# A change to a kernel

A Trainium2 kernel in Tile. Each change is traced through the code before it is run; then its result is given, and at the end why.

## The inputs

From the reference program:

~~~python
D_MODEL = 1024
BATCH = 1
SEQ = 128
DEPTH = 2
DEC_BATCH = 1
DEC_SEQ = 512
PAST_LEN = 128
GRID_W = 64
HEAD_DIM = 64
EPS = 1e-6
NA_HEADS = 8
NA_WIDTH = NA_HEADS * HEAD_DIM
NA_KR = 8
NA_KC = 16
GLA_HEADS = 4
GLA_DK = 64
GLA_DV = 128
GLA_KW = GLA_HEADS * GLA_DK
GLA_VW = GLA_HEADS * GLA_DV
GLA_RANK = 16
GLA_GATE_NORM = 16.0
GLA_CHUNK = 64
GQA_HEADS = 16
GQA_KV_HEADS = 4
GQA_GROUP = GQA_HEADS // GQA_KV_HEADS
C_QW = GQA_HEADS * HEAD_DIM
C_KW = GQA_KV_HEADS * HEAD_DIM
C_IN = C_QW + 2 * C_KW
ROPE_THETA = 10000.0
ROPE_AXIS_DIM = HEAD_DIM // 2
Q_BLOCK = 128
D_FF = 2816
CONV_W = 3
N_AB = (DEPTH + 1) // 2
N_C = DEPTH // 2
AB_IN = 3 * NA_WIDTH + 2 * GLA_KW + 2 * GLA_VW + 2 * GLA_RANK
AB_OUT = NA_WIDTH + GLA_VW
kernel_name = "hybrid_na_gla_gqa_prefix_dit_step"
~~~

The reference program's inputs, by name, type and shape:

~~~text
x_prompt: float32 [1, 128, 1024]
x_sample: float32 [1, 512, 1024]
cache_na_k: float32 [1, 1, 8, 128, 64]
cache_na_v: float32 [1, 1, 8, 128, 64]
state_gla_fwd: float32 [1, 1, 4, 64, 128]
state_gla_bwd: float32 [1, 1, 4, 64, 128]
cache_gqa_k: float32 [1, 1, 4, 128, 64]
cache_gqa_v: float32 [1, 1, 4, 128, 64]
c: float32 [1, 1024]
c_ctx: float32 [1024]
ada_w: float32 [2, 1024, 6144]
ada_b: float32 [2, 6144]
norm_mix_g: float32 [2, 1024]
norm_ffn_g: float32 [2, 1024]
ab_w_in: float32 [1, 1024, 3104]
ab_w_out: float32 [1, 1024, 1024]
na_rpb: float32 [1, 8, 15, 31]
gla_w2_fwd: float32 [1, 16, 256]
gla_b2_fwd: float32 [1, 256]
gla_w2_bwd: float32 [1, 16, 256]
gla_b2_bwd: float32 [1, 256]
gla_norm_g: float32 [1, 512]
gqa_w_in: float32 [1, 1024, 1536]
gqa_w_out: float32 [1, 1024, 1024]
gqa_q_norm_g: float32 [1, 64]
gqa_k_norm_g: float32 [1, 64]
ffn_w_up: float32 [2, 1024, 5632]
ffn_conv_w: float32 [2, 3, 5632]
ffn_conv_b: float32 [2, 5632]
ffn_w_down: float32 [2, 2816, 1024]
final_norm_g: float32 [1024]
~~~

## The kernel

This version passes the check below. Parts that the changes do not touch are left out, as marked.

~~~python
# ... lines 1 to 3 stand in the diff
from concourse import mybir
from concourse._compat import with_exitstack
F32 = mybir.dt.float32
F32R = mybir.dt.float32r
I32 = mybir.dt.int32
AF = mybir.ActivationFunctionType
ALU = mybir.AluOpType
AX = mybir.AxisListType
P = 128
D = 1024
KD = 8
LAT = 512
CTX = 128
NT = LAT + CTX
HN = NT // 2
W1 = 644
NF = 22
EPS = 1e-6
# ... lines 22 to 24 left out
def kernel_body(ctx: ExitStack, tc: tile.TileContext, a: dict, o: dict):
    nc = tc.nc
    PSUM = bass.MemoryType.PSUM
    cp = ctx.enter_context(tc.tile_pool(name="cp", bufs=1))
    wp = ctx.enter_context(tc.tile_pool(name="wp", bufs=3))
    sp = ctx.enter_context(tc.tile_pool(name="sp", bufs=2))
    hp = ctx.enter_context(tc.tile_pool(name="hp", bufs=KD))
    xp = ctx.enter_context(tc.tile_pool(name="xp", bufs=KD))
    np_ = ctx.enter_context(tc.tile_pool(name="np", bufs=3))
    ps2 = ctx.enter_context(tc.tile_pool(name="ps2", bufs=2, space=PSUM))
    ps1 = ctx.enter_context(tc.tile_pool(name="ps1", bufs=2, space=PSUM))
    phase = [None]
    def T(name, tag, dt=F32, n=NT, bufs=None):
        return phase[0].tile([P, n], dt, tag=tag, name=name, bufs=bufs)
    def N(name, dt=F32):
        return np_.tile([P, NT], dt, tag="n", name=name)
    def X(name):
        return xp.tile([P, NT], F32, tag="x", name=name)
    def HL():
        return hp.tile([P, NT], F32R, tag="hh", name="hh"), hp.tile([P, NT], F32R, tag="hl", name="hl")
    def PS(name):
        return ps2.tile([P, 2, 512], F32, tag="ps", name=name)
    def P1(name, tag="p1"):
        return ps1.tile([P, 512], F32, tag=tag, name=name, bufs=2 if tag == "p1" else 1)
# ... lines 49 to 56 left out
    def halves(t):
        return t[:, 0:NT].rearrange("p (h n) -> p h n", h=2)
# ... lines 59 to 70 left out
    one1 = cp.tile([P, P], F32, tag="one1", name="one1")
# ... lines 72 to 74 left out
    ones128 = cp.tile([P, 2], F32, tag="ones128", name="ones128")
# ... lines 76 to 80 left out
    glag = const("glag", [P, 4])
# ... lines 82 to 85 left out
    mask32 = const("mask32", [P, len(LEVELS), 32])
    def split(hi, lo, src, eng=None):
# ... lines 88 to 93 stand in the diff
        return nc.gpsimd if every and turn[0] % every == 0 else nc.vector
    stage_ = ["begin"]
    def load(src, n=1024):
        w = wp.tile([P, 1024], F32, tag="ws", name="ws", bufs=NWS)
        nc.sync.dma_start(w[:, 0:n], src)
        return w[:, 0:n]
    def weights(src, n=1024, m=128, raw=None):
        w = load(src, n) if raw is None else raw
        pieces = []
# ... lines 103 to 109 stand in the diff
            return [x[:, j:j + m] for x in pieces[i]]
        return part
    def step(ps, w, k, hh, hl, h, start, stop):
        whi, wlo = w(k)
        s = slice(h * HN, h * HN + HN)
# ... lines 115 to 121 stand in the diff
        def half(hs):
            for cs in TOG[bool(make)][hs[-1]]:
                for q, k in enumerate(order):
                    yield [lambda c=c, h=h: step(ps[c, h], ws[c], k, *H[k], h, q == 0, q == len(order) - 1) for h in hs for c in cs]
                for h in hs:
                    for c in cs:
                        done(c, h, ps[c, h])
# ... lines 129 to 134 left out
        steps(half((1,)))
    def steps(gen, at=None, insert=None):
        with ExitStack() as behind:
            n = 0
# ... lines 139 to 149 stand in the diff
        def half(h):
            for c, w in enumerate(ws):
                ps = P1("mm")[:, 0:HN]
                for q, k in enumerate(order):
                    yield [lambda: step(ps, w, k, *H[k], h, q == 0, q == len(order) - 1)]
# ... lines 155 to 162 stand in the diff
            w = weights(src, n)
            banks = Banks(kinds[c % len(kinds)])
            for h in range(2):
                ps = banks(h)
                for q, k in enumerate(order):
                    step(ps, w, k, *H[k], h, q == 0, q == len(order) - 1)
                    yield
                with tc.high_priority(offset=EVAC):
                    done(first + c, h, ps)
                yield
    def run(gen):
        for _ in gen:
            pass
# ... lines 176 to 178 left out
        def add(self, gen):
            self.queue.append(gen)
        def first(self, gen):
            self.queue.insert(0, gen)
        def some(self, n, m=0):
# ... lines 184 to 197 left out
        def until(self, gen):
            while gen in self.queue:
                self.some(1)
# ... lines 201 to 203 left out
    mod = {}
    def spread_modulation(w, g, name):
        n = len(g)
        ps = P1("ada", name)
# ... lines 208 to 210 left out
        row = sp.tile([P, 256], F32, tag="adarow", name="adarow")[:, 0:128 * n]
        nc.scalar.copy(row, ps[:, 0:128 * n])
        pt = ps[:, 256:260]
        for i in range(n):
            nc.tensor.matmul(pt[:, 2 * i:2 * i + 2], row[:, 128 * i:128 * i + 128], sel, start=True, stop=True)
        return pt
# ... lines 217 to 227 stand in the diff
            n = VECTORS.index((l, g))
            acc = sp.tile([P, KD, 2, 2], F32, tag="adacc", name="adacc", bufs=2)
            for k in range(KD):
                for j in range(2):
                    w = T("wa", "wa", n=512, bufs=NWA)
# ... lines 233 to 246 left out
    def first_modulation(k, w):
        pt = spread_modulation(w, (0, 1), "p1")
        m = cp.tile([P, 2, 2], F32, tag=f"fm{k}", name=f"fm{k}")
        nc.vector.tensor_tensor(m, pt[:, 0:4].rearrange("p (g v) -> p g v", g=2), adab[:, 0, 0:2, k:k + 1].to_broadcast([P, 2, 2]), ALU.add)
        s = cp.tile([P, 2], F32, tag=f"fs{k}", name=f"fs{k}")
        nc.vector.tensor_scalar(s, m[:, 1, :], 1.0, normg[:, 0, k:k + 1], ALU.add, ALU.mult)
        return lambda v, k: s[:, v:v + 1], lambda v, k: m[:, 0, v:v + 1]
    def inv_rms(dst, src, n):
        x = sp.tile([P, 40], F32, tag="nx", name="nx", bufs=3)[:, 0:n]
        nc.vector.tensor_scalar_add(x, src, EPS)
        inv_root(dst, x, n)
    def inv_root(dst, x, n, rows=P, vector=True):
# ... lines 259 to 280 left out
    def diagonal(d, r, n):
        eye = ident[0:n, 0:n].rearrange("p (o i) -> p o i", o=1).to_broadcast([n, 5, n])
        nc.vector.tensor_tensor(d.rearrange("p (j i) -> p j i", j=5), eye, r.to_broadcast([n, 5, n]), ALU.mult)
    def spread(out_halves, r, rows):
        d = N("diag")
        diagonal(d[:, 0:NT], r, P)
        for h in range(2):
            nc.tensor.matmul(out_halves[rows, h, 0:HN], one1[:, rows], d[:, h * HN:(h + 1) * HN], start=True, stop=True)
    HALF = (slice(0, HN), slice(HN, NT))
    SEGS = (((0, HN, 0),), ((HN, LAT, 0), (LAT, NT, 1)))
    class Norm:
        def __init__(self, xs, whole=False):
            self.xs, self.acc, self.sums = xs, N("acc"), {}
            self.early = KD if whole else KD - 1
        def add(self, k, hs):
            s = slice(HN * hs[0], HN * hs[-1] + HN)
            dst = self.acc if k == 0 else np_.tile([P, NT], F32, tag="nq", name="sq", bufs=2)
            nc.scalar.activation(dst[:, s], self.xs[k][:, s], AF.Square)
            if 0 < k < self.early:
                nc.vector.tensor_tensor(self.acc[:, s], self.acc[:, s], dst[:, s], ALU.add)
            if k == KD - 1:
                for h in hs:
                    self.sums[h] = (self.acc, dst)[:KD + 1 - self.early]
        def squares(self, tiles, h):
            n, rows = 2 * len(tiles), tiles[0].stop - tiles[0].start
            x = sp.tile([P, 40], F32, tag="nx", name="nx", bufs=3)[0:rows, 0:n]
# ... lines 307 to 317 left out
        def rstd(self, hs, vector):
            n = 5 * len(hs)
            x = self.squares([slice(HN * hs[0] + 64 * j, HN * hs[0] + 64 * j + 64) for j in range(n)], hs[0])
            r = sp.tile([P, 10, 2], F32, tag="r", name="r")[0:64, 0:n]
            inv_root(r.rearrange("p a b -> p (a b)"), x, 2 * n, 64, vector)
            def spreader(i, h):
                d = np_.tile([64, HN], F32, tag="nd", name="diag", bufs=1)
                diagonal(d, r[:, 5 * i:5 * i + 5, 0:1], 64)
                def spread():
                    spread.out = P1("rstd", ("mm", "po")[h])[:, 0:HN]
# ... lines 328 to 333 stand in the diff
        segs = [(slice(b, e), slice(b - HN * h, e - HN * h), v) for b, e, v in SEGS[h]]
# ... lines 335 to 344 stand in the diff
            with tc.manual_schedule(engines=MANUAL):
                todo = []
                for k in range(KD):
# ... lines 348 to 354 stand in the diff
                for m in todo:
                    run(m)
        def spread():
            ins = rs[1]()
            rs[1] = rs[1].out
            return ins
        make.spread = spread
        return H, make
    def residual(x, ps, h, gate, m, old=None):
        old = x if old is None else old
        for b, e, v in SEGS[h]:
            nc.vector.scalar_tensor_tensor(x[:, b:e], ps[:, b - HN * h:e - HN * h], gate[:, v, m:m + 1], old[:, b:e], ALU.mult, ALU.add)
    def into_norm(xs, gate, begin, srcs, H, n=1024, olds=None, final=False):
        norm = Norm(xs)
        def done(m, h, ps):
            if h == 0 and xs[m] is None:
                xs[m] = X("x")
            residual(xs[m], ps, h, gate, m, olds and olds[m])
            if m < first and h == 1:
# ... lines 374 to 380 stand in the diff
        G = {}
        groups = ((0, 8), (8, 15), (15, 22))
        def conv(dst, u, c):
            nc.vector.tensor_scalar(dst[:, 0:641], u[:, 1:642], cw[:, l, c, 1:2], cw[:, l, c, 3:4], ALU.mult, ALU.add)
            nc.vector.scalar_tensor_tensor(dst[:, 0:641], u[:, 0:641], cw[:, l, c, 0:1], dst[:, 0:641], ALU.mult, ALU.add)
            nc.vector.scalar_tensor_tensor(dst[:, 0:641], u[:, 2:643], cw[:, l, c, 2:3], dst[:, 0:641], ALU.mult, ALU.add)
        us = {}
        def up_done(c, h, ps):
# ... lines 389 to 401 left out
            v, g = (T(n, "cv", n=W1, bufs=4) for n in ("val", "gate"))
            conv(v, us[c - 1], j)
            conv(g, us[c], NF + j)
            nc.scalar.activation(g[:, 0:641], g[:, 0:641], AF.Silu)
# ... lines 406 to 427 stand in the diff
        H, make = modulator(xs, rs, mods)
        together(srcs[0:3], H, up_done, make)
        up(3, 16)
        for gi in (1, 2):
# ... lines 432 to 443 stand in the diff
                slot = T("v", tag, n=512, bufs=bufs)
            vs.append(slot[:, n * (t % per):n * (t % per) + n])
        for c in range(n // 256):
            ws = [weights(src[c, q], 1024, 256) for q in range(2)]
            for t in range(5):
                ps = P1("tm", ("mm", "po")[t % 2])[:, 0:256]
                s = slice(128 * t, 128 * t + 128)
                for k in range(KD):
# ... lines 452 to 456 left out
                    if k % 2:
                        yield
                dst = vs[t][:, 256 * c:256 * c + 256]
                if t % 2:
# ... lines 461 to 466 stand in the diff
        for e in range(2):
            q = T("q", tag, F32R, bufs=bufs)
            ph, pl = slice(64 * e, 64 * e + 64), slice(64 - 64 * e, 128 - 64 * e)
            nc.scalar.copy(q[ph], x[ph])
            nc.vector.tensor_tensor(q[pl], x[ph], q[ph], ALU.subtract)
            qs.append(q)
        return qs
    def by_blocks(x, h, ps):
        grid = x[:, 0:LAT].rearrange("p (b r i) -> p r b i", b=4, r=8)
# ... lines 476 to 481 left out
    def C(name, dt=F32):
        return T(name, "c", dt, bufs=NC0)
    def layer0(H, raws):
        fill = Fill()
        fill.defer = D0
        stash = {}
        kg, qg = [], []
        def kq_done(c, h, ps):
            if h == 0:
                stash[c] = C("kqg")
                (kg if c < 2 else qg).append(stash[c])
            if c < 2:
                nc.scalar.copy(stash[c][:, HALF[h]], ps)
# ... lines 495 to 500 stand in the diff
        nc.vector.memset(zero[:, 0:256], 0.0)
        lrs = []
        for c in range(2):
            t = C("lrs", F32R)[:, 0:512].rearrange("p (k m) -> p k m", m=P)
# ... lines 505 to 509 left out
        ps = PS("lr")
        for k in range(KD):
            for y in H[k]:
                for h in range(2):
                    nc.tensor.matmul(ps[:, h, 0:HN], lrs[k // 4][:, k % 4, :], y[:, h * HN:(h + 1) * HN],
# ... lines 515 to 521 stand in the diff
                rg.append(X("rg"))
            nc.scalar.copy(rg[c][:, HALF[h]], ps)
        outs = [None] * 4
        heads = {}
        def qk_done(c, h, ps):
# ... lines 527 to 536 left out
            _, kk, l = heads[m]
            for e, k in enumerate(kk):
                ph, pl = slice(64 * e, 64 * e + 64), slice(64 - 64 * e, 128 - 64 * e)
                nc.scalar.copy(k[ph, HALF[h]], ps[ph])
                nc.vector.tensor_tensor(l[ph, HALF[h]], ps[ph], k[ph, HALF[h]], ALU.subtract)
                nc.vector.tensor_copy(k[pl, HALF[h]], k[ph, HALF[h]])
            if h == 1:
                kx = sp.tile([P, CTX], F32, tag="kx", name="kx")
                nc.scalar.copy(kx, ps[:, 192:320])
# ... lines 546 to 558 stand in the diff
        mins, logs, cum = {}, {}, {}
        keys = [(m, d) for m in range(2) for d in range(2)]
        for m, d in keys:
            ps = PS("gate")
# ... lines 563 to 573 left out
        for key in keys:
# ... lines 575 to 582 left out
            fill.some(RG2)
        with tc.issue_after(last.ins):
            S, OT, att = {}, {}, {}
# ... lines 586 to 591 stand in the diff
                    if SALL:
                        fill.some(0, 99)
                    gla_states(m, kg[m], cum[m, 0], cum[m, 1], vg, S, fill)
                elif kind == "o":
                    last = gla_out(m, qg[m], cum[m, 0], cum[m, 1], vg, att, S, OT, fill)
# ... lines 597 to 600 left out
        fill.until(g_va)
        with tc.issue_after(last):
            for t in rg:
# ... lines 604 to 618 stand in the diff
        for c in range(2):
            kc, x, y = N("kc")[:, 0:512], C("kch", F32R)[:, 0:512], C("kcl", F32R)[:, 0:512]
            nc.sync.dma_start(kc, a["na_kc"][:, 4 * c:4 * c + 4, :].rearrange("p h t -> p (h t)"))
# ... lines 622 to 644 stand in the diff
    def col_pairs():
        return ((0, slice(0, 64)), (1, slice(64, 128)))
    def expo(dst, src):
        return nc.scalar.activation(dst, src, AF.Exp, scale=1.0 / 16.0)
    def gla_scores(m, k, q, F, G, fill):
# ... lines 650 to 666 left out
        for li, h in enumerate(LEVELS):
            A, B = (k, q) if h == 0 else level(h)
# ... lines 669 to 687 left out
        res = {}
# ... lines 689 to 747 left out
    def gla_out(m, q, F, G, vg, att, S, OT, fill):
# ... lines 749 to 754 left out
        for e, pe in col_pairs():
            h = 2 * m + e
            ps = PS("go")
            for t in range(5):
# ... lines 759 to 761 left out
                if t < 4:
                    nc.tensor.matmul(dst, S[m, 0][pe, t, :], qd[0][pe, s], start=False, stop=False)
                    nc.tensor.matmul(dst, S[m, 1][pe, 3 - t, :], qd[1][pe, s], start=False, stop=True)
            fill.some(ROUT)
            x = X("got")
            nc.scalar.copy(x[:, 0:512], ps[:, 0, :])
# ... lines 768 to 802 stand in the diff
                        with tc.issue_after(fill.after):
# ... lines 804 to 809 stand in the diff
            u["p"] = p = view()
            nc.vector.tensor_reduce(mx[:, 0:n], s, axis, ALU.max, negate=True)
            if scale is not None:
                nc.vector.tensor_tensor(mx[:, 0:n], mx[:, 0:n], scale, ALU.mult)
            for i in range(n):
                kw = {} if scale is None else {"scale": scale[:, i:i + 1]}
                dst, src = (p[i], s[:, i]) if n > 1 else (halves(p[0]), s)
                nc.scalar.activation(dst, src, AF.Exp, bias=mx[:, i:i + 1], accum_out=sm[:, i:i + 1], **kw)
            u["sm"] = sm
        def norm():
            sm = u["sm"]
# ... lines 821 to 827 stand in the diff
        units = []
        def unit(bp, e, mates):
            u = {}
# ... lines 831 to 837 stand in the diff
                    b = 2 * bp + i
                    c0 = (0, 8, 24, 32)[b]
                    qv = q[e][:, 128 * b:128 * b + 128]
                    kv = lambda t: t[:, 0:LAT].rearrange("p (r c) -> p r c", c=64)[:, :, c0:c0 + 32]
# ... lines 842 to 850 stand in the diff
                    for t in range(3):
                        nc.tensor.transpose(u["pt"][i][:, 128 * t:128 * t + 128], u["p"][i][:, 128 * t:128 * t + 128], ident)
            def gather():
                u["x"] = [T("napx", "napx", n=512, bufs=4) for _ in range(2)]
# ... lines 855 to 908 left out
    class OutProjection:
        def __init__(self, src, first, gate):
            self.src, self.first, self.gate = src, first, gate
        def half(self, f, outs):
            parts = {}
            for k in range(4):
                parts[k] = HL()
                split(*parts[k], outs[f + k], (nc.vector, nc.gpsimd)[OPOOL])
            return parts, [self.src[m][:, 128 * f:128 * f + 512] for m in range(KD)]
        def begin(self, outs, xs):
            parts, srcs = self.half(self.first, outs)
            return products(srcs, parts, lambda m, h, ps: residual(xs[m], ps, h, self.gate, m), (("mm", "mm"),), 512)
# ... lines 921 to 927 stand in the diff
        fill = Fill()
        cosT, sinT = (T(n, "rope", n=512, bufs=2) for n in ("cosT", "sinT"))
        nc.sync.dma_start(cosT[:, 0:LAT], a["rope"][0])
        nc.sync.dma_start(sinT[:, 0:LAT], a["rope"][1])
        rq = T("rq", "rq", n=100, bufs=1).rearrange("p (c n) -> p c n", c=10)
        stash = {}
        def head_pair(c, h, ps, gain):
# ... lines 935 to 942 left out
            for t in range(5):
                for g in range(0, P, 32):
                    nc.tensor.matmul(st[g:g + 32, 2 * t:2 * t + 2], sq[:, 128 * t + g:128 * t + g + 32], blk64, start=True, stop=True)
            r = rq[:, c]
# ... lines 947 to 953 stand in the diff
            return x, r
        KK, KL, KX, KXL = [], [], [], []
        kx = N("gkx")[:, 0:512].rearrange("p (h t) -> p h t", h=4)
        kxh, kxl = (T(n, "gkx", F32R, n=512, bufs=2).rearrange("p (h t) -> p h t", h=4) for n in ("gxh", "gxl"))
        nc.sync.dma_start(kx, a["gqa_kc"])
        def k_done(c, h, ps):
# ... lines 960 to 963 left out
            rs = PS("krs")
            for e in range(2):
                spread(rs, r.rearrange("p (t c) -> p t c", c=2)[:, :, e:e + 1], slice(64 * e, 64 * e + 64))
            nc.vector.tensor_tensor(halves(x), halves(x), rs[:, :, 0:HN], ALU.mult)
            nc.gpsimd.dma_start(o["gqa_k"][c], x[:, LAT:NT])
            for e in range(2):
                h = 2 * c + e
# ... lines 971 to 983 stand in the diff
                KXL.append(xl)
        qs = []
# ... lines 986 to 992 left out
        first = {}
# ... lines 994 to 1002 left out
        vc = T("gvc", "gvc", n=256, bufs=1)
        nc.sync.dma_start(vc, a["gqa_vc"])
        vs = v[0:4] + [vc]
        outs = []
        outs = []
# ... lines 1008 to 1054 left out
        fill.defer = D2
        proj = OutProjection(a["w_gqao"], 0, mod[1, 2])
        ys = []
        def first_half():
            ys.extend(X("x") if i < 4 else T("x", "gt", bufs=5) for i in range(KD))
            gen = proj.begin(outs, ys)
            for i in range(KD):
                nc.sync.dma_start(ys[i], spill[i])
            yield from gen
# ... lines 1064 to 1079 stand in the diff
            x = X("x")
            nc.sync.dma_start(x, src[k])
            xs.append(x)
        return xs
    def scoped(name, fn):
        stage_[0] = name
        with tc.tile_pool(name=name, bufs=NV2) as phase[0]:
# ... lines 1087 to 1092 stand in the diff
            norm.add(k, (0, 1))
        rs = norm.rstd((0, 1), True)
        for r in rs:
            r()
        rs = [r.out for r in rs]
        H = {k: HL() for k in range(KD)}
        ws = []
        for k in range(KD):
# ... lines 1101 to 1118 stand in the diff
        gain = lambda k: normg[:, 4, k:k + 1]
        xg = [hp.tile([P, NT], F32, tag="hh", name="xg") for _ in range(KD)]
        ys = [hp.tile([P, NT], F32, tag="hl", name="ya") for _ in range(KD)]
# ... lines 1122 to 1157 left out
    xs, rs = scoped("mix0", lambda: layer0(H, raws))
    rs = scoped("ffn0", lambda: conv_ffn(0, xs, rs, norm_scale(0, 4, 1), VECTORS[3:]))
    xs, rs = scoped("mix1", mix1)
# ... lines 1161 to 1167 stand in the diff
D0 = 0
D1 = 30
# ... lines 1170 to 1176 left out
RFIN = 4
# ... lines 1178 to 1180 left out
ORDER = ("a0", "s0", "a1", "o0", "q0", "s1", "o1")
GQAFILL = ((), (), ((1, 2),), ((1, 3),), ((1, 4),), ((1, 5),), (), ())
# ... lines 1183 to 1189 stand in the diff
AT1 = 14
RG3 = 1
# ... lines 1192 to 1196 left out
NC0 = 16
AHEAD = 300
# ... lines 1199 to 1205 stand in the diff
    ar = {k: np.asarray(v) for k, v in i.items()}
    def fm(v):
        return v.reshape(-1, P).T
# ... lines 1209 to 1256 left out
    bias = np.full((8, P, 3, 256), -1e30, f)
    for n, (b, c0) in enumerate(((0, 0), (1, 8), (3, 32))):
        qc, kc = 16 * b + qi, c0 + kj
        cs = np.clip(qc - 8, 0, 48)
# ... lines 1261 to 1274 left out
    row, col = (t // 64).astype(f), (t % 64).astype(f)
# ... lines 1276 to 1303 left out
~~~

## The check

Each version is built for the chip and then run in the instruction-level simulator with its race detector on. The run must end, and the outputs must be finite and agree with the reference within bounds. A version can fail by a data race, a semaphore race, a deadlock, NaN or inf, wrong values, a read of memory that it has not written, or a refusal by the build. The simulator fills memory that was never written with NaN and refuses most reads of bytes that still belong to an earlier tile. Tile gives a tile its slot at its first write; tiles of one tag take their slots in the order in which the code first writes them, while other ready work may be reordered; a deadlock over slots is found when the kernel is built.

## Change 1, to the kernel above

~~~diff
--- before.py
+++ after.py
@@ -1,3 +1,4 @@
+import itertools
 from contextlib import ExitStack
 import concourse.bass as bass
 import concourse.tile as tile
@@ -88,6 +89,7 @@
         nc.scalar.copy(hi, src)
         (eng or nc.vector).tensor_tensor(lo, src, hi, ALU.subtract)
     turn = [0]
+    barrier = []
     def helper():
         turn[0] += 1
         every = WPOOL.get(stage_[0], 0)
@@ -103,7 +105,10 @@
         for b in range(0, n, 512):
             e = min(b + 512, n)
             hi, lo = (wp.tile([P, 512], F32R, tag=t, name=t, bufs=2 * NWH) for t in ("wh", "wl"))
-            split(hi[:, 0:e - b], lo[:, 0:e - b], w[:, b:e], helper())
+            with ExitStack() as behind:
+                for ins in barrier:
+                    behind.enter_context(tc.issue_after(ins))
+                split(hi[:, 0:e - b], lo[:, 0:e - b], w[:, b:e], helper())
             pieces.append((hi, lo))
         def part(k):
             i, j = divmod(k * m, 512)
@@ -115,7 +120,12 @@
         for (x, y, st, sp_) in ((wlo, hh, start, False), (whi, hl, False, False), (whi, hh, False, stop)):
             nc.tensor.matmul(ps, x, y[:, s], start=st, stop=sp_)
     def together(srcs, H, done, make=None, raws=None, n=1024):
-        ws = [weights(src, n, raw=r) for src, r in zip(srcs, raws or [None] * 3)]
+        ws = []
+        for src, r in zip(srcs, raws or [None] * 3):
+            if raws and len(ws) == 2:
+                barrier[:] = [marks[0, BK], marks[1, BK]]
+            ws.append(weights(src, n, raw=r))
+        barrier.clear()
         a, b = PS("mm"), PS("mm")
         ps = {(c, h): (a, b)[h][:, c, 0:HN] if c < 2 else P1("mm")[:, 0:HN] for c in range(3) for h in range(2)}
         order = list(H)
@@ -139,11 +149,13 @@
             for fs in gen:
                 for f in fs:
                     if n == at:
-                        behind.enter_context(tc.issue_after(insert().ins))
+                        ins = insert().ins
+                        behind.enter_context(tc.issue_after(ins))
                     f()
                     n += 1
             if at is not None and n <= at:
-                insert()
+                ins = insert().ins
+        return ins if at is not None else None
     def finish(srcs, H, done, norm, n=1024, first=0, final=False):
         ws = [weights(src, n) for src in srcs]
         order = list(H)
@@ -155,8 +167,13 @@
                 done(first + c, h, ps)
         steps(half(0))
         r0, = norm.rstd((0,), NV[0])
-        steps(half(1), AT0[n != 512], r0)
-        return r0.out, norm if final else norm.rstd((1,), NV[1])[0]
+        ins = steps(half(1), AT0[n != 512], r0)
+        if final:
+            return r0.out, norm
+        with ExitStack() as behind:
+            if SSA:
+                behind.enter_context(tc.issue_after(ins))
+            return r0.out, norm.rstd((1,), NV[1])[0]
     def products(srcs, H, done, kinds=(("mm", "mm"),), n=1024, first=0):
         order = list(H)
         for c, src in enumerate(srcs):
@@ -217,11 +234,11 @@
     def new_mod(l, g):
         m = mod[l, g] = cp.tile([P, 2, KD], F32, tag=f"mod{l}{g}", name=f"mod{l}{g}")
         return m
-    def modulations(todo, tag):
+    def modulations(todo, room):
         cs = {}
         for v in range(2):
             for j in range(2):
-                cs[v, j] = b = T("sb", tag, n=512, bufs=4)
+                cs[v, j] = b = room()[:, 0:512]
                 nc.sync.dma_start(b, a["crow"][:, D * v + 512 * j:D * v + 512 * j + 512].to_broadcast([P, 512]))
                 nc.scalar.activation(b, b, AF.Silu)
         for l, g in todo:
@@ -328,6 +345,7 @@
                     return nc.tensor.matmul(spread.out, one1[0:64, :], d, start=True, stop=True)
                 return spread
             return [spreader(i, h) for i, h in enumerate(hs)]
+    marks = {}
     def modulate(H, k, t, x, r, h, mods):
         A, B = mods
         hi, lo = H[k]
@@ -335,10 +353,16 @@
         for s, w, v in segs:
             nc.vector.scalar_tensor_tensor(t[:, w], x[:, s], A(v, k), r[:, w], ALU.mult, ALU.mult)
         for s, w, v in segs:
-            nc.scalar.activation(hi[:, s], t[:, w], AF.Identity, bias=B(v, k))
+            marks[0, k] = nc.scalar.activation(hi[:, s], t[:, w], AF.Identity, bias=B(v, k)).ins
+        if k in (PKB if stage_[0] == "begin" else PK)[h]:
+            for s, w, v in segs:
+                nc.scalar.activation(t[:, w], t[:, w], AF.Identity, bias=B(v, k))
+            s, w = slice(HN * h, HN * h + HN), slice(0, HN)
+            nc.gpsimd.tensor_tensor(lo[:, s], t[:, w], hi[:, s], ALU.subtract)
+            return
         yield
         for s, w, v in segs:
-            nc.vector.scalar_tensor_tensor(lo[:, s], t[:, w], B(v, k), hi[:, s], ALU.add, ALU.subtract)
+            marks[1, k] = nc.vector.scalar_tensor_tensor(lo[:, s], t[:, w], B(v, k), hi[:, s], ALU.add, ALU.subtract).ins
     def modulator(xs, rs, mods):
         H = {k: HL() for k in range(KD)}
         def make(h):
@@ -348,7 +372,7 @@
                     if k % 2 == 0:
                         t = N("h")
                     m = modulate(H, k, t[:, HN * (k % 2):HN * (k % 2) + HN], xs[k], rs[h], h, mods)
-                    next(m)
+                    next(m, None)
                     todo.append(m)
                     if len(todo) > MLAG:
                         run(todo.pop(0))
@@ -374,7 +398,7 @@
                 norm.add(m, (0, 1))
             elif m >= first:
                 norm.add(m, (h,))
-        first = KD - (6 if n == 512 else 3)
+        first = KD - (FIN if n == 512 else 3)
         begin(done)
         return list(finish(srcs[first:], H, done, norm, n, first, final))
     def conv_ffn(l, xs, rs, mods, todo=(), final=False):
@@ -406,22 +430,30 @@
             hi, lo = T("ghi", "gh", F32R, bufs=NG), T("glo", "gl", F32R, bufs=NG)
             p = us[c - 1][:, 0:NT]
             nc.vector.tensor_tensor(p[:, 0:512], v[:, 0:512], g[:, 0:512], ALU.mult)
-            nc.vector.tensor_tensor(p[:, 512:640], v[:, 513:641], g[:, 513:641], ALU.mult)
+            last = nc.vector.tensor_tensor(p[:, 512:640], v[:, 513:641], g[:, 513:641], ALU.mult)
+            if SPACE:
+                paced[0] = last.ins
             split(hi, lo, p)
             G[j] = (hi, lo)
         kinds = ("ps", ("mm", "po"), "ps", ("p1", "p1"))
         srcs = [a["wu"][l, j + NF * g] for j in range(NF) for g in range(2)]
-        side = modulations(todo, "sb") if todo else iter(())
+        side = modulations(todo, lambda: T("sb", "sb", n=512, bufs=4)) if todo else iter(())
         gate = lambda: mod[l, 5]
-        def beside(done):
+        paced = [None]
+        def beside(done, rate):
+            owed = [0.0]
             def both(c, h, ps):
                 done(c, h, ps)
-                if h == 1:
-                    next(side, None)
-                    next(side, None)
+                owed[0] += rate / 2
+                while owed[0] >= 1:
+                    owed[0] -= 1
+                    with ExitStack() as behind:
+                        if paced[0] is not None:
+                            behind.enter_context(tc.issue_after(paced[0]))
+                        next(side, None)
             return both
         def up(c0, c1):
-            run(products(srcs[c0:c1], H, beside(up_done), kinds, first=c0))
+            run(products(srcs[c0:c1], H, beside(up_done, SUP), kinds, first=c0))
         def parts(gi):
             f0, f1 = groups[gi]
             return [a["wd"][l, m, :, f0 * 128:f1 * 128] for m in range(KD)], {j - f0: G[j] for j in range(f0, f1)}, (f1 - f0) * 128
@@ -432,12 +464,12 @@
             f0, f1 = groups[gi]
             up(2 * f0, 2 * f0 + 4)
             ws, g, n = parts(gi - 1)
-            run(products(ws, g, beside(lambda m, h, ps: residual(xs[m], ps, h, gate(), m)), kinds, n))
+            run(products(ws, g, beside(lambda m, h, ps: residual(xs[m], ps, h, gate(), m), SDN), kinds, n))
             up(2 * f0 + 4, 2 * f1)
         ws, g, n = parts(2)
         run(side)
         return into_norm(xs, gate(), lambda done: run(products(ws[0:KD - 3], g, done, kinds, n)), ws, g, n, final=final)
-    def tokens_major(src, n, H, vs, tag, bufs=None):
+    def tokens_major(src, n, H, vs, tag, bufs=None, out=None):
         per = 512 // n
         for t in range(5):
             if t % per == 0:
@@ -461,6 +493,8 @@
                     nc.vector.tensor_copy(dst, ps)
                 else:
                     nc.scalar.copy(dst, ps)
+                if out is not None and t < 4 and c == n // 256 - 1:
+                    nc.sync.dma_start(out[s, :], vs[t])
                 yield
     def stack_q(x, tag, bufs):
         qs = []
@@ -495,6 +529,7 @@
             else:
                 nc.scalar.mul(stash[c][:, HALF[h]], ps, 0.125)
         together([a["w_ab"][c] for c in range(3)], H, kq_done, raws=raws)
+        barrier[:] = [marks[0, 7], marks[1, 7]]
         wl_ = C("lrw")[:, 0:256].rearrange("p (k m) -> p k m", m=32)
         nc.sync.dma_start(wl_, a["w_lr"])
         zero = C("lrz")
@@ -515,7 +550,14 @@
                                      start=(k == 0 and y is H[k][0]), stop=(k == KD - 1 and y is H[k][1]))
         lr = C("lr")
         nc.vector.tensor_copy(halves(lr)[0:64], ps[0:64, :, 0:HN])
-        run(products([a["w_ab"][3]], H, kq_done, (("p1", "p1"),), first=3))
+        side = modulations(VECTORS[0:3], lambda: T("sb", "napx", n=512, bufs=4))
+        if SIDE == 0:
+            next(side)
+        q1 = products([a["w_ab"][3]], H, kq_done, (("p1", "p1"),), first=3)
+        if Q1 == 0:
+            run(q1)
+        if SIDE == 1:
+            next(side)
         vg, va, rg = [], [], []
         def rg_done(c, h, ps):
             if h == 0:
@@ -546,13 +588,18 @@
                 nc.gpsimd.dma_start(o["na_k"][m], kx)
         def qk(m):
             return products([a["w_ab"][4 + m], a["w_ab"][8 + m]], H, qk_done, first=2 * m)
+        if Q1 == 1:
+            fill.add(q1)
         g_vg = tokens_major(a["w_vg"], 512, H, vg, "v2")
         fill.add(g_vg)
         fill.add(products([a["w_ab"][12 + m] for m in range(4)], H, rg_done, (("mm", "po"),)))
-        g_va = tokens_major(a["w_va"], 512, H, va, "v2")
+        if Q1 == 2:
+            fill.add(q1)
+        g_va = tokens_major(a["w_va"], 512, H, va, "v2", out=values)
         fill.add(g_va)
         nxt = qk(0)
-        fill.aside.append(modulations(VECTORS[0:3], "napx"))
+        barrier.clear()
+        fill.aside.append(side)
         gscan = N("gscan")
         nc.gpsimd.memset(gscan, 1.0)
         nc.gpsimd.memset(gscan.rearrange("p (c t) -> p c t", t=128)[:, :, 0:1], 0.0)
@@ -586,6 +633,8 @@
             def piece(kind, m):
                 nonlocal last
                 if kind == "a":
+                    if m:
+                        fill.until(q1)
                     att.update(gla_scores(m, kg[m], qg[m], cum[m, 0], cum[m, 1], fill))
                 elif kind == "s":
                     fill.until(g_vg)
@@ -604,15 +653,12 @@
                 last = nc.scalar.activation(t, t, AF.Silu)
         nc.gpsimd.dma_start(o["na_v"], va[4][:, 0:512])
         vw = {}
-        for b in range(4):
-            c0 = (0, 8, 24, 32)[b]
-            for t in range(2):
-                v = T("vw", "v2", n=512)
-                for r in range(4):
-                    row = 4 * t + r
-                    p0 = (row % 2) * 64 + c0
-                    nc.sync.dma_start(v[32 * r:32 * r + 32, :], va[row // 2][p0:p0 + 32, :])
-                vw[b, t] = v
+        grid = values.rearrange("(r c) n -> r c n", c=64)
+        for t in range(2):
+            for b in range(4):
+                c0 = (0, 8, 24, 32)[b]
+                v = vw[b, t] = T("vw", "v2", n=512)
+                nc.sync.dma_start(v, grid[4 * t:4 * t + 4, c0:c0 + 32, :])
         vc = T("vc", "v2", n=512)
         nc.sync.dma_start(vc, a["na_vc"])
         kch, kcl = [], []
@@ -622,23 +668,37 @@
             split(x, y, kc)
             kch.append(x.rearrange("p (h t) -> p h t", h=4))
             kcl.append(y.rearrange("p (h t) -> p h t", h=4))
-        late = gla_finish(OT, rg, fill)
+        late = []
+        g_late = gla_finish(OT, rg, late)
+        if LATE == 0:
+            run(g_late)
+        else:
+            fill.add(g_late)
         with tc.issue_after(last.ins):
             fill.until(nxt)
             fill.defer = D1
-            for m in range(4):
-                nxt = qk(m + 1) if m < 3 else None
-                if nxt:
-                    fill.first(nxt)
-                else:
-                    proj = OutProjection(a["w_abo"], 4, mod[0, 2])
-                    xs = load_x(a["xT"])
-                    fill.add(proj.begin([None] * 4 + late, xs))
-                q, kk, l = heads.pop(m)
-                outs[m] = C("nao")
-                pipeline(na_units(m, q, kk, l, kch, kcl, vw, vc, va[4], outs[m]), fill, RNA)
-                fill.until(nxt)
+            xs, proj = [], OutProjection(a["w_abo"], 4, mod[0, 2])
+            def first_half():
+                with tc.issue_after(fill.after):
+                    gen = proj.begin([None] * 4 + late, xs)
+                yield from gen
+            def units():
+                for m in range(4):
+                    nxt = qk(m + 1) if m < 3 else None
+                    if nxt:
+                        fill.first(nxt)
+                    else:
+                        fill.until(g_late)
+                        xs.extend(load_x(a["xT"]))
+                        fill.add(first_half())
+                    q, kk, l = heads.pop(m)
+                    outs[m] = C("nao")
+                    yield from na_units(m, q, kk, l, kch, kcl, vw, vc, va[4], outs[m])
+                    fill.until(nxt)
+            pipeline(units(), fill, RNA)
             fill.all()
+        if WEND:
+            stage_[0] = "end"
         return xs, proj.end(outs, xs)
     def rev(t):
         return t[:, ::-1]
@@ -768,35 +828,42 @@
             nc.scalar.copy(x[:, 512:640], ps[:, 1, 0:128])
             OT[h] = x
         return last.ins
-    def gla_finish(OT, rg, fill):
-        ps = P1("gss")
-        pv = ps[:, 0:40].rearrange("p (h t c) -> p h t c", h=4, c=2)
+    def gla_finish(OT, rg, res):
+        x = sp.tile([P, 40], F32, tag="nx", name="nx", bufs=3)
         for h in range(4):
+            ps = P1("gss", GB)
             sq = N("gsq")
             nc.scalar.activation(sq[:, 0:NT], OT[h][:, 0:NT], AF.Square)
             for t in range(5):
-                nc.tensor.matmul(pv[:, h, t, :], sq[:, 128 * t:128 * t + 128], ones128, start=True, stop=True)
+                for g in range(0, P, GS):
+                    nc.tensor.matmul(ps[g:g + GS, 2 * t:2 * t + 2], sq[:, 128 * t + g:128 * t + g + GS], ones128, start=True, stop=True)
+            nc.vector.tensor_scalar_add(x[:, 10 * h:10 * h + 10], ps[:, 0:10], EPS)
+            yield
         r = sp.tile([P, 4, 5, 2], F32, tag="gr", name="gr", bufs=1)
-        inv_rms(r.rearrange("p h t c -> p (h t c)"), ps[:, 0:40], 40)
-        res = []
+        inv_root(r.rearrange("p h t c -> p (h t c)"), x, 40)
+        yield
         for h in range(4):
-            rs = PS("grs")
-            spread(rs, r[:, h, :, 0:1], slice(0, 128))
+            d = N("diag")
+            diagonal(d[:, 0:NT], r[:, h, :, 0:1], P)
             x = OT[h]
-            nc.vector.scalar_tensor_tensor(halves(x), halves(x), glag[:, h:h + 1], rs[:, :, 0:HN], ALU.mult, ALU.mult)
+            for i in range(2):
+                s = HALF[i]
+                rs = P1("grs", GB)[:, 0:HN]
+                nc.tensor.matmul(rs, one1, d[:, s], start=True, stop=True)
+                nc.vector.scalar_tensor_tensor(x[:, s], x[:, s], glag[:, h:h + 1], rs, ALU.mult, ALU.mult)
             nc.gpsimd.tensor_tensor(x[:, 0:NT], x[:, 0:NT], rg[h][:, 0:NT], ALU.mult)
             res.append(x)
-            fill.some(RFIN)
-        return res
+            yield
     def small(n):
         return sp.tile([P, 2], F32, tag=n, name=n, bufs=6)
     def pipeline(units, fill, rate):
-        n = len(units)
-        for i in range(n + 3):
+        window = [{}] * 3
+        for u in itertools.chain(units, [{}] * 2):
+            window = [u] + window[0:2]
             for lag, stage in ((0, "scores"), (0, "exps"), (2, "gather"), (2, "values"), (1, "norm"), (1, "turn")):
-                if 0 <= i - lag < n and stage in units[i - lag]:
+                if stage in window[lag]:
                     with tc.high_priority(offset=AHEAD):
-                        last = units[i - lag][stage]()
+                        last = window[lag][stage]()
                     if last is not None:
                         fill.after = last.ins
                     if fill.after is not None and rate in PACED:
@@ -804,6 +871,7 @@
                             fill.some(rate)
                     else:
                         fill.some(rate)
+    units_ = [0]
     def soft(u, n, axis, view, scale):
         def exps():
             s, mx, sm = u["s"], small("mx"), small("sm")
@@ -821,7 +889,9 @@
             nc.vector.reciprocal(sm[:, 0:n], sm[:, 0:n])
             for i in range(n):
                 w = u["p"][i] if n > 1 else u["p"][i][:, 0:NT]
-                nc.vector.tensor_scalar_mul(w, w, sm[:, i:i + 1])
+                units_[0] += 1
+                e = PNORM[0 if scale is None else 1]
+                (nc.gpsimd if e and units_[0] % e == 0 else nc.vector).tensor_scalar_mul(w, w, sm[:, i:i + 1])
         u["exps"], u["norm"] = exps, norm
         return u
     def na_units(m, q, kk, kl, kch, kcl, vw, vc, vctx, ot):
@@ -831,7 +901,7 @@
             ph = slice(64 * e, 64 * e + 64)
             h = 2 * m + e
             def scores():
-                bias = T("bias", "v2", n=512).rearrange("p (b k) -> p b k", b=2)
+                bias = T("bias", "bias", n=512, bufs=NBI).rearrange("p (b k) -> p b k", b=2)
                 nc.sync.dma_start(bias, a["na_bias"][h][:, bp:bp + 2, :])
                 ps = PS("nas")
                 for i in range(2):
@@ -842,9 +912,10 @@
                     nc.tensor.matmul(ps[:, i, 0:256], qv, kv(kk[e]), start=True, stop=False)
                     nc.tensor.matmul(ps[:, i, 0:256], qv[ph], kv(kl)[ph], start=False, stop=True)
                     nc.tensor.matmul(ps[:, i, 256:384], qv, kch[h // 4][:, h % 4, :], start=True, stop=False)
-                    nc.tensor.matmul(ps[:, i, 256:384], qv[ph], kcl[h // 4][ph, h % 4, :], start=False, stop=True)
+                    last = nc.tensor.matmul(ps[:, i, 256:384], qv[ph], kcl[h // 4][ph, h % 4, :], start=False, stop=True)
                 nc.vector.tensor_tensor(ps[:, :, 0:256], ps[:, :, 0:256], bias, ALU.add)
                 u["s"] = ps[:, :, 0:384]
+                return last
             def turn():
                 u["pt"] = [P1("napt") for _ in range(2)]
                 for i in range(2):
@@ -921,7 +992,7 @@
         def end(self, outs, xs, olds=None):
             parts, srcs = self.half(4 - self.first, outs)
             def begin(done):
-                run(products(srcs[0:2], parts, done, ("ps", "ps"), 512))
+                run(products(srcs[0:KD - FIN], parts, done, ("ps", ("p1", "p1")), 512))
             return into_norm(xs, self.gate, begin, srcs, parts, 512, olds)
     def layer1(xs, rs, mods):
         H, make = modulator(xs, rs, mods)
@@ -947,7 +1018,7 @@
             inv_rms(r, st[:, 0:10], 10)
             y = T("gy", "gt", bufs=5)
             nc.vector.stream_shuffle(y[:, 0:LAT], x[:, 0:LAT], SWAP16)
-            late = c > 2
+            late = c > YL
             (nc.vector, nc.gpsimd)[YPOOL and late].tensor_tensor(y[:, 0:LAT], y[:, 0:LAT], sinT[:, 0:LAT], ALU.mult)
             nc.gpsimd.tensor_tensor(x[:, 0:LAT], x[:, 0:LAT], cosT[:, 0:LAT], ALU.mult)
             (nc.vector, nc.gpsimd)[APOOL and late].tensor_tensor(x[:, 0:LAT], x[:, 0:LAT], y[:, 0:LAT], ALU.add)
@@ -971,13 +1042,14 @@
                 ph, pl = slice(64 * e, 64 * e + 64), slice(64 - 64 * e, 128 - 64 * e)
                 k, l = T("gkk", "gk", F32R, bufs=8), T("gkl", "gk", F32R, bufs=8)
                 xh, xl = kxh[:, h, :], kxl[:, h, :]
-                for dst in (ph, pl):
+                ve = [nc.gpsimd if (KP >> i) & 1 else nc.vector for i in range(5)]
+                nc.scalar.copy(k[:, LAT:NT], kx[:, h, :])
+                ve[4].tensor_tensor(l[:, LAT:NT], kx[:, h, :], k[:, LAT:NT], ALU.subtract)
+                for i, dst in enumerate((ph, pl)):
                     nc.scalar.copy(k[dst, 0:LAT], x[ph, 0:LAT])
                     nc.scalar.copy(xh[dst], x[ph, LAT:NT])
-                    nc.vector.tensor_tensor(l[dst, 0:LAT], x[ph, 0:LAT], k[ph, 0:LAT], ALU.subtract)
-                    nc.vector.tensor_tensor(xl[dst], x[ph, LAT:NT], xh[ph], ALU.subtract)
-                nc.scalar.copy(k[:, LAT:NT], kx[:, h, :])
-                nc.vector.tensor_tensor(l[:, LAT:NT], kx[:, h, :], k[:, LAT:NT], ALU.subtract)
+                    ve[i].tensor_tensor(l[dst, 0:LAT], x[ph, 0:LAT], k[ph, 0:LAT], ALU.subtract)
+                    ve[2 + i].tensor_tensor(xl[dst], x[ph, LAT:NT], xh[ph], ALU.subtract)
                 KK.append(k)
                 KL.append(l)
                 KX.append(xh)
@@ -1064,16 +1136,19 @@
         gens = {m: project(m) for m in range(2, 8)}
         for m in range(2, 8):
             fill.add(gens[m])
-        for m in range(8):
-            if m == 5:
-                fill.add(first_half())
-            pipeline(units_of(m, *qs[m]), fill, RGQA)
-            fill.until(gens.get(m + 2 if LEAD else m + 1))
+        def units():
+            for m in range(8):
+                if m == 5:
+                    fill.add(first_half())
+                yield from units_of(m, *qs[m])
+                fill.until(gens.get(m + 2))
+        pipeline(units(), fill, RGQA)
         fill.all()
         xs = ys[0:4] + [None] * 4
         return xs, proj.end(outs, xs, ys)
     dp = ctx.enter_context(tc.tile_pool(name="dp", bufs=1, space=bass.MemoryType.DRAM))
     spill = dp.tile([KD, P, NT], F32, tag="spill", name="spill")
+    values = dp.tile([LAT, 512], F32, tag="values", name="values")
     def load_x(src):
         xs = []
         for k in range(KD):
@@ -1087,6 +1162,9 @@
             return fn()
     raws = []
     def begin():
+        warm = P1("warm", "mm")
+        for _ in range(NWARM):
+            nc.tensor.matmul(warm[:, 0:128], one1, one1, start=True, stop=True)
         xs = load_x(a["xT"])
         norm = Norm(xs, True)
         for k in range(KD):
@@ -1101,18 +1179,19 @@
             w = T("aw", "aw", n=2048, bufs=KD)
             nc.sync.dma_start(w, a["ada_w01"][k])
             ws.append(w)
-            if k in (0, 2, 4):
+            if k in RAWAT:
                 raws.append(load(a["w_ab"][len(raws)]))
         for k in range(KD):
-            mods = first_modulation(k, ws[k])
-            t = N("h")
-            for h in range(2):
-                run(modulate(H, k, t[:, HN * h:HN * h + HN], xs[k], rs[h], h, mods))
+            with tc.high_priority(offset=BPRI):
+                mods = first_modulation(k, ws[k])
+                t = N("h")
+                for h in range(2):
+                    run(modulate(H, k, t[:, HN * h:HN * h + HN], xs[k], rs[h], h, mods))
         return H
     H = scoped("begin", begin)
     def mix1():
         for k in range(KD):
-            nc.gpsimd.dma_start(spill[k], xs[k])
+            (nc.sync, nc.gpsimd, nc.scalar)[SPQ].dma_start(spill[k], xs[k])
         return layer1(xs, rs, norm_scale(1, 1, 2))
     def ffn1():
         r0, norm = conv_ffn(1, xs, rs, norm_scale(1, 4, 3), final=True)
@@ -1161,7 +1240,29 @@
     scoped("ffn1", ffn1)
 VECTORS = tuple((0, g) for g in range(2, 6)) + tuple((1, g) for g in range(6))
 NWA = 3
-RNA = 2
+RNA = 1.5
+FIN = 5
+NWARM = 0
+KP = 28
+YL = 2
+SPQ = 0
+SSA = 1
+SPACE = 0
+SUP = 2
+SDN = 2
+PNORM = (0, 0)
+GOTX = 1
+GS = 32
+LATE = 1
+GB = "p1"
+SIDE = 1
+Q1 = 0
+BK = 4
+BPRI = 0
+RAWAT = (0, 2, 4)
+PK = ((1, 3, 5, 7), (1, 3, 5, 7))
+PKB = ((3, 6), ())
+WEND = 1
 RGQA = 0.4
 LEAD = 1
 EVAC = 200
@@ -1183,7 +1284,7 @@
 PACED = (0.44,0.4,0.36,0.5,0.6,0.33)
 WPOOL = {'mix0': 2}
 OPOOL = 0
-YPOOL = 0
+YPOOL = 1
 APOOL = 0
 NV = (False, True)
 AT0 = (18, 16)
@@ -1199,7 +1300,8 @@
 NWS = 2
 NWH = 3
 NG = 10
-NV2 = 13
+NV2 = 11
+NBI = 2
 def arrange(i):
     import numpy as np
     f = np.float32
~~~

### Trace

1. The diff, in order.
- `barrier` wraps the weight `split` in `issue_after`; `together` fills it from `marks`.
- `steps` returns `ins`; `finish` puts the second `rstd` behind it.
- `modulations` takes `room`.
- `modulate` records `marks` and gains a ScalarE/GpSimd branch (`PK`, `PKB`).
- `FIN` = 5 replaces 6; `end` has three leading products, kinds `("ps", ("p1","p1"))`.
- `beside` gets a rate.
- `tokens_major` writes DRAM `values`; `vw` is read from it.
- `side`, `q1`, `g_late` and `units()` are reordered generators; `pipeline` uses a window.
- `gla_finish` uses 32-column matmuls and tag `p1`.
- `bias` gets its own tag (2 slots); `NV2` goes 13 to 11.
- `KP`, `YPOOL` move work to GpSimd; spills go to SP; `NWARM` is 0.

2. Could a `marks` key be missing? In `begin`, `PKB = ((3,6), ())`. For k=4, neither half takes the early return, so `marks[0,4]` and `marks[1,4]` exist; k=7 likewise. `layer0` reads only these. Both instructions precede the splits in code, so the added edges point backwards and form no cycle among themselves. `barrier` is cleared inside `together` and after `nxt = qk(0)`; the generators added to `fill` earlier pull weights later, without it, while `q1`, run at once with `Q1 = 0`, pulls its weights under it.

3. The new branch of `modulate`. `hi` is written from `t + B`, then `t` is rewritten in place by the same `Identity` with bias, then `nc.gpsimd.tensor_tensor(lo[:, s], t[:, w], hi[:, s], ...)`. For h=1, segs cover 320:512 and 512:640; w covers 0:192 and 192:320, so `t[:,0:320]` is complete. All are SBUF, legal for GpSimd. The early `return` exhausts the generator: `next(m, None)` tolerates it, and `run(m)` later does nothing. The write of `t` after its read by `hi` is a dependency on a tile, which is tracked.

4. `steps`: is `ins` always bound? With `FIN`=5 and n=512, `half(1)` gives 5 × 4 = 20 calls. `AT0[0]` = 18 is met at n=18, so `insert()` runs once. The inserted `rstd` takes tag `"mm"`; the open accumulator is `P1("mm")`, where "mm" is only the name and the tag is `p1`. Thus calls 18 and 19, ordered behind the insertion, hold no slot that it needs. No cycle.

5. `finish` holds five weight sets of one 512-wide piece: 5 of `2 * NWH` = 6 slots. `srcs[0:3]` and `first = 3` agree: m = 0..2 are done by `begin`, 3..7 by `finish`. The counts close.

6. `beside`: SUP=2 gives 1.0 per call, two calls per product, hence two `next` per product as before, one of them earlier. `paced[0]` stays None because SPACE=0.

7. Slots of `v2`. Trips: vg 5, va 5, the four `kt` of `gla_states`, then vw 8 and vc 1, against 11. At va[4], ten are taken, and one is left for the `kt` tiles of `s1`, which come before vw[0,0]. The `vw` tiles need vg's five, freed after `gla_out`, which is earlier in code, and va[0..3], freed after their DMA to `values`. At the end vw 8 + vc 1 + va[4] 1 = 10. `bias` no longer draws here. Bytes: two slots of 2 KiB dropped, two of 2 KiB added: net zero.

8. `values`: who writes it first? In the last c (c=1 for n=512), `out[s, :]` with s = 128t..128t+128, t=0..3, writes all 512 rows after both column halves of `vs[t]` were copied. `fill.until(g_va)` precedes the `vw` reads in code. The Trainium skill says that DMAs on one queue are not ordered with each other, so a semaphore must come between. `values` is a pool tile, so that dependency is tracked as for `spill`. Rows for b, t: grid rows 4t..4t+3, columns c0..c0+31; partition 32r+i receives token 64(4t+r)+c0+i. The old code read `va[row//2]` at (row%2)*64+c0: the same token. The destination is [128,512], the source [4,32,512]; 65536 elements each. Whether the builder demands equal shapes is not printed; this remains a small build risk.

9. `gla_finish`. For g=0,32,64,96, `sq[:, 128t+g : +32]` is K=128, M=32, into `ps[g:g+32, 2t:2t+2]`. Each starts and stops, so clearing a quadrant's bits loses no sum. All 128 partitions × 10 columns are written before `ps[:, 0:10]` is read. The output partitions select column tiles, at legal starts; the row tile is the whole array. `x` columns 10h..10h+9 fill 40 after h=3. The spread writes 320 columns per P1, within one bank, and multiplies each half by it; PSUM is touched only by TensorE and VectorE.

10. Can tag `p1` lock up? `turn` holds both slots until `gather`, one iteration later, and `fill.some` may place `gss` between. The `gss` matmul waits for `gather`, which needs only the transposes and `napx`, not `gss`. RNA=1.5 is not in PACED, so no `issue_after(fill.after)` is added there. The later pair waits for `gss`, which waits on nothing later. `napx` is held by `side`'s four `sb` tiles until it ends; `fill.some(0, 99)` before state pieces appears to drain it if SALL is set, but that body is left out.

11. `mod[0, 2]` is now looked up before the unit loop. `side` must have passed its first vector. Its yields are left out; the GLA pieces lie between, with many `fill.some` calls. Nothing printed shows it unfinished.

12. `units()` pulled lazily. For m=0, `qk(1)` goes first in the queue; after m=0's units, `fill.until(nxt)` completes it before `heads.pop(1)`. At m=3, `fill.until(g_late)` fills `late` with four tiles before `first_half` uses it. `load_x` writes eight X tiles: four take `rg`'s slots, four wait for OT's readers, the splits in `first_half`, which need `late` only. `fill.after` is non-None since `scores` now returns `last`. The window plus two empty units flushes lag 2.

13. `KP`=28: bits 2, 3, 4 are set, so `xl` and the tail of `l` go to GpSimd. For i=1, `xl[pl]` reads `x[ph]`, `xh[ph]`; `xh[ph]` was written at i=0. Inputs and output start in different halves on GpSimd, all SBUF. The Trainium skill describes cores working on native partitions and states no refusal of this shift; some risk remains. With `YPOOL`=1, `y` and `sinT` are SBUF.

14. `warm` is never written with NWARM=0, so it takes no slot at a first write. Spills on SP remain tracked accesses of a pool tile.

15. Weighing: no certain fault was met. The riskiest new access is the round trip through `values`, closed by `fill.until(g_va)` and the tracked `dp` tile. Residual risks are the DMA shape, the partition shift on GpSimd, and the early `mod[0, 2]`. The forecast is a pass.

Verdict before the run: it passes the check (chance of passing: 71 in 100).

### Result

The version passed the check.

## Why change 1 passed

A near version deadlocked:

~~~text
DeadlockException: Deadlock detected!
Tile vw_3129 (needed by I-3130, InstDMACopy from kernel.py::646) is waiting for a slot of tag 'v2' of pool 'mix0' (bufs=11); all of that tag's slots are held by v_2191, v_2192, v_2193, v_2194, v_2195, vw_3099, vw_3104, vw_3109, vw_3114, vw_3119, vw_3124.
Tile x_4213 (needed by I-4214, InstDMACopy from kernel.py::1134) is waiting for a slot of tag 'x' (without tag= or offset=, a tile's tag is its name) of pool 'xp' (bufs=8); all of that tag's slots are held by got_2801, got_2845, got_3019, got_3061, rg_1274, rg_1529, rg_1702, rg_2109.
[cut]
~~~

From that version to this one (the hunks that bear on the fault; 12 others are left out):

~~~diff
--- before.py
+++ after.py
@@ -450,10 +465,10 @@
             up(2 * f0, 2 * f0 + 4)
             ws, g, n = parts(gi - 1)
-            run(products(ws, g, beside(lambda m, h, ps: residual(xs[m], ps, h, gate(), m)), kinds, n))
+            run(products(ws, g, beside(lambda m, h, ps: residual(xs[m], ps, h, gate(), m), SDN), kinds, n))
             up(2 * f0 + 4, 2 * f1)
         ws, g, n = parts(2)
         run(side)
         return into_norm(xs, gate(), lambda done: run(products(ws[0:KD - 3], g, done, kinds, n)), ws, g, n, final=final)
-    def tokens_major(src, n, H, vs, tag, bufs=None):
+    def tokens_major(src, n, H, vs, tag, bufs=None, out=None):
         per = 512 // n
         for t in range(5):
@@ -479,4 +494,6 @@
                 else:
                     nc.scalar.copy(dst, ps)
+                if out is not None and t < 4 and c == n // 256 - 1:
+                    nc.sync.dma_start(out[s, :], vs[t])
                 yield
     def stack_q(x, tag, bufs):
@@ -579,5 +596,5 @@
         if Q1 == 2:
             fill.add(q1)
-        g_va = tokens_major(a["w_va"], 512, H, va, "v2")
+        g_va = tokens_major(a["w_va"], 512, H, va, "v2", out=values)
         fill.add(g_va)
         nxt = qk(0)
@@ -637,13 +654,10 @@
         nc.gpsimd.dma_start(o["na_v"], va[4][:, 0:512])
         vw = {}
-        for b in range(4):
-            c0 = (0, 8, 24, 32)[b]
-            for t in range(2):
-                v = T("vw", "v2", n=512)
-                for r in range(4):
-                    row = 4 * t + r
-                    p0 = (row % 2) * 64 + c0
-                    nc.sync.dma_start(v[32 * r:32 * r + 32, :], va[row // 2][p0:p0 + 32, :])
-                vw[b, t] = v
+        grid = values.rearrange("(r c) n -> r c n", c=64)
+        for t in range(2):
+            for b in range(4):
+                c0 = (0, 8, 24, 32)[b]
+                v = vw[b, t] = T("vw", "v2", n=512)
+                nc.sync.dma_start(v, grid[4 * t:4 * t + 4, c0:c0 + 32, :])
         vc = T("vc", "v2", n=512)
         nc.sync.dma_start(vc, a["na_vc"])
@@ -1128,4 +1149,5 @@
     dp = ctx.enter_context(tc.tile_pool(name="dp", bufs=1, space=bass.MemoryType.DRAM))
     spill = dp.tile([KD, P, NT], F32, tag="spill", name="spill")
+    values = dp.tile([LAT, 512], F32, tag="values", name="values")
     def load_x(src):
         xs = []
~~~

The tightest place is tag `v2` in `mix0`, now 11 slots. In the old loop, when the `vw` tiles are first written, `va` holds five slots. The old loop filled every `vw[b, t]` straight from `va[row // 2]` with `b` outermost, so `va[0]` and `va[1]` were read until `vw[3, 0]`, and `va[2]` and `va[3]` until `vw[3, 1]`. The seventh `vw` in that order is `vw[3, 0]`, and 5 + 6 = 11.

The near version's message shows this: `vw_3129` waits while five `v_` and six `vw_` tiles hold all 11. Its copy is itself one of the reads that would free `va`.

The line that keeps the new version right is `nc.sync.dma_start(out[s, :], vs[t])` with `out=values`. `va[0]` to `va[3]` are freed by a copy that depends on no `vw` slot. The `vw` loads then read DRAM through `grid`, so at the end 8 `vw`, `vc` and `va[4]` need 10.

The rule comes from the language (slot at first write) and the message. The kernel before change 1 had the old loop but `NV2 = 13`, and 5 + 8 = 13 fitted. The waiting `x_4213` is likely a consequence, since its eight slots are held by `got` and `rg`; the message is cut.

The trace in hindsight. Step 7 decided it: it counts `v2` against 11 and names the DMA to `values` as what frees `va[0..3]`. It does not state that the old loop needed 12 there: `vw[3, 0]` must have a slot before `va[0]` and `va[1]` are free, and 5 + 7 = 12.

Step 12, "which need `late` only", is false: `half` also writes four pairs from `HL()`, whose 8 slots per tag were held by `H`. The last `qk`, finished earlier in code, frees them.

Step 10 (the `SALL` draining) and step 11 (the yields of `side`) rested on left-out lines. The result settles the DMA shape doubt of step 8, the early `mod[0, 2]` of step 11, and that build and simulator accept the shifted GpSimd operands of step 13. It says nothing of the chip there.

To carry over. When a change lowers a tag's slot count, count at each first write every tile of the tag that still has an access to come, source tiles not yet fully read and destinations already written among them; if together with the new tile they exceed its slots, check that some copy frees the sources without needing a new slot of it.
